# A change to a kernel

A Trainium2 kernel in Tile. Each change is traced through the code before it is run; then its result is given, and at the end why.

## The inputs

From the reference program:

~~~python
D_MODEL = 1024
BATCH = 1
SEQ = 256
DEPTH = 2
N_META = 16
HEAD_DIM = 64
A_Q_HEADS = D_MODEL // HEAD_DIM
A_KV_HEADS = A_Q_HEADS // 4
IDX_HEADS = 8
IDX_DIM = 64
B_HEADS = D_MODEL // HEAD_DIM
D_FF = 4 * D_MODEL
BLOCK = 128
TOPK_MAX = 256
ROPE_THETA = 10000.0
EPS = 1e-6
N_A = DEPTH // 2
N_B = DEPTH - N_A
A_Q_W = A_Q_HEADS * HEAD_DIM
A_KV_W = A_KV_HEADS * HEAD_DIM
IDX_Q_W = IDX_HEADS * IDX_DIM
A_SPLITS = (A_Q_W, A_Q_W + A_KV_W, A_Q_W + 2 * A_KV_W,
            A_Q_W + 2 * A_KV_W + IDX_Q_W, A_Q_W + 2 * A_KV_W + IDX_Q_W + IDX_DIM)
A_IN_W = A_SPLITS[-1] + IDX_HEADS
B_W = B_HEADS * HEAD_DIM
KV_IN_W = 2 * B_W + B_HEADS
N_MIXERS = 2
N_CONV_LAYERS = (DEPTH + N_MIXERS - 1) // N_MIXERS
N_ATTN_LAYERS = DEPTH // N_MIXERS
CONV_WIDTH = 3
ATT_HEADS = 8
ATT_HEAD_DIM = D_MODEL // (2 * ATT_HEADS)
Q_BLOCK = 128
PEER_HEADS = 8
PEER_KEYS = 128
PEER_N_EXPERTS = PEER_KEYS * PEER_KEYS
PEER_TOPK = 16
PEER_QK_DIM = 256
PEER_HALF = PEER_QK_DIM // 2
def setup_inputs(seed=0):
    out = dict(first_inputs(seed))
    for name, value in second_inputs(seed + 1).items():
        if name != "x":
            out[name + "_2"] = value
    return out
def setup_inputs(seed=0):
    import zlib
    import numpy as np
    out = dict(_drawn_inputs(seed))
    spreads = {}
    factors = {'a_q_gain': 8.0,
     'a_k_gain': 8.0,
     'kv_norm': 6.09,
     'kv_k_gain': 8.0,
     'b_q_gain': 8.0,
     'attn_subln_g_2': 23.29}
    for name, (base, spread) in spreads.items():
        noise = np.random.default_rng([zlib.crc32(name.encode()), seed]).standard_normal(out[name].shape)
        drawn = base * np.exp(spread * noise) if base else spread * noise
        out[name] = __import__('jax').numpy.asarray(drawn.astype(out[name].dtype))
    for name, factor in factors.items():
        out[name] = (out[name] * factor).astype(out[name].dtype)
    return out
~~~

## The kernel

This version passes the check below. Parts that the changes do not touch are left out, as marked.

~~~python
import math
from contextlib import ExitStack
import numpy as np
from ml_dtypes import bfloat16
import concourse.bass as bass
import concourse.tile as tile
from concourse import mybir
F32 = mybir.dt.float32
F32R = mybir.dt.float32r
BF = mybir.dt.bfloat16
F16 = mybir.dt.float16
U32 = mybir.dt.uint32
# ... lines 13 to 15 left out
AX = mybir.AxisListType
# ... lines 17 to 20 left out
D = 1024
# ... lines 22 to 31 left out
GATHER = (32, 32)
# ... lines 33 to 44 left out
def _const_layout():
    off = 0
    for name, n in (("ident", 128), ("swap", 128), ("dup_i", 128), ("dup_s", 128), ("cos", T),
                    ("sin", T), ("cb", 128), ("nc01", 128), ("hsel", 32), ("hselT", 512), ("iota", 128), ("one", 16), ("oneT", 512),
# ... lines 49 to 53 left out
def _constants():
# ... lines 55 to 87 left out
    put("iota", np.broadcast_to(np.arange(128, dtype=np.float32), (128, 128)))
# ... lines 89 to 136 left out
def _qkv_order():
    order = []
    for h in range(8):
        order += [128 * h, D + 128 * h]
        if 0 < h < 6:
            order.append(2 * D + 128 * (h - 1))
    return order + [2 * D + 128 * h for h in range(5, 8)]
def arrays(i):
# ... lines 145 to 155 left out
    q, k, v, qi, ki, wi = np.split(w, [1024, 1280, 1536, 2048, 2112], axis=1)
    o["w_in"] = _tiles(np.concatenate([_pad(np.concatenate([ki, wi], 1), 128), qi, k, v[:, :128], q[:, qo],
                                v[:, 128:]], 1))
    o["w_ao"] = _half_tiles(i["a_w_out"][0][qo])
    for l in range(2):
        o[f"w1_{l}"] = _tiles(i["mlp_w1"][l])
        o[f"w2_{l}"] = _tiles(i["mlp_w2"][l])
    kv = i["kv_w"]
    o["w_fox"] = _tiles(np.concatenate(
        [_pad(kv[:, 2048:], 128)] +
        [kv[:, :512], i["b_w_q"][0][:, :512], kv[:, 1024:1536], i["b_w_q"][0][:, 512:], kv[:, 512:1024],
         kv[:, 1536:2048]], 1))
    wc = i["conv_w_in_2"][0]
    o["w_conv"] = _tiles(np.concatenate(
        [wc[:, q + m:q + m + 128] for m in range(0, D, 128) for q in (D, 2 * D, 0)], 1))
    o["w_co"] = _half_tiles(i["conv_w_out_2"][0])
    wa = i["attn_w_qkv_2"][0]
    o["w_qkv"] = _tiles(np.concatenate(
        [wa[:, q:q + 128] for q in _qkv_order()], 1))
    o["w_do"] = _half_tiles(i["attn_w_o_2"][0])
    for l in range(2):
        for s in range(2):
            o[f"ada_{l}{s}"] = i["ada_w_2"][l, s].T.reshape(24, 128, D)
        o[f"w_pq{l}"] = _tiles(i["peer_w_q_2"][l])
        o[f"sk{l}"] = i["peer_sub_keys_2"][l].transpose(2, 0, 1).reshape(128, 256)
        o[f"u{l}"] = i["peer_u_2"][l].reshape(128, 128, 8, 128).transpose(1, 3, 2, 0).reshape(128, 128, 1024)
        o[f"v{l}"] = i["peer_v_2"][l].reshape(128, 128, 1024)
        o[f"ur{l}"] = i["peer_u_2"][l].reshape(16384, 1024)
    o["w_bo"] = _half_tiles(i["b_w_out"][0])
    return {n: np.ascontiguousarray(a) for n, a in o.items()}
class Weights:
    def __init__(self, k, plan, raw_bufs):
# ... lines 188 to 194 stand in the diff
        self.loaded = self.done = self.ready = self.used = 0
        self.raws, self.parts = {}, {}
    def widen(self, stack, stages=(), count=0, raw=True):
        self.split[1] = self.k.pool("split3", 1, stack=stack)
        self.held[1].clear()
# ... lines 200 to 206 stand in the diff
    def slot(self, c):
        return int(c < self.limit and c % 3 == 2)
    def free(self, c):
        slot = self.slot(c)
# ... lines 211 to 218 stand in the diff
            slot = self.raw_slot(self.loaded)
# ... lines 220 to 226 stand in the diff
    def take(self):
        t, slot = self.raws.pop(self.done)
        self.done += 1
        self.room[slot] += 1
        return t
    def prep(self):
        nc = self.k.nc
        raw = self.take()
        slot = self.slot(self.ready)
        self.held[slot].append(self.ready)
        pool = self.split[slot]
        hi = pool.tile([128, 1024], F32R, name="whi")
        lo = pool.tile([128, 1024], F32R, name="wlo")
        nc.scalar.copy(hi, raw)
        nc.vector.tensor_sub(lo, raw, hi)
        self.parts[self.ready] = hi, lo
        self.ready += 1
        self.load()
    def next(self, ready=3):
        while self.ready < self.used + ready and self.done < len(self.plan) and self.free(self.ready):
            self.prep()
        t = self.parts.pop(self.used)
        self.used += 1
        return t
class Carved:
    def __init__(self, rows):
        self.rows, self.row, self.rings = rows, 0, {}
    def tile(self, shape, dt, name, bufs=1):
        n = math.prod(shape[1:])
        if name not in self.rings:
            bufs *= 2
            r = -(-n // self.rows.shape[2])
            self.rings[name] = [self.rows[:, self.row + i * r:self.row + i * r + r].rearrange("p r t -> p (r t)")
                                for i in range(bufs)]
            self.row += r * bufs
        ring = self.rings[name]
        ring.append(ring.pop(0))
        return ring[-1][:shape[0], :n]
# ... lines 265 to 267 left out
class Kernel:
    def __init__(self, ctx, tc, a, out):
# ... lines 270 to 272 left out
        self.sg = None
# ... lines 274 to 278 left out
    def drain(self):
        if self.bg is not None:
# ... lines 281 to 283 left out
    def pool(self, name, bufs, space=None, stack=None):
        kw = {} if space is None else {"space": space}
        return (stack or self.ctx).enter_context(self.tc.tile_pool(name=name, bufs=bufs, **kw))
    def bank(self, tag="g"):
        ring = self.rings[tag]
        n = ring[0]
        ring.append(ring.pop(0))
        return self.psum.tile([128, 512], F32, name=f"{tag}{n}", tag=f"bank{n}")
    def phase(self, **banks):
        self.rings, n = {}, 0
        for tag, count in banks.items():
            self.rings[tag] = list(range(n, n + count))
            n += count
# ... lines 297 to 302 left out
    def at(self, d, f, *args):
        self.later.setdefault(self.clock + d, []).append((f, args))
    def step(self):
        self.clock += 1
        for f, args in self.later.pop(self.clock, ()):
            f(*args)
        if self.bg is not None:
            self.credit += self.rate
            while self.credit >= 1:
                self.credit -= 1
                if next(self.bg, self) is self:
                    self.bg_done = True
    def tick(self):
        if self.sg is not None:
            self.scredit += self.srate
            while self.scredit >= 1:
                self.scredit -= 1
                next(self.sg, None)
    def flush(self):
        while self.later:
# ... lines 323 to 330 left out
    def project_two(self, x, n0, n):
        nc = self.nc
        zs = [self.bank(), self.bank()]
        ws = [self.w.next(ready=2), self.w.next(ready=1)]
        for k in range(KT):
            for z, w in zip(zs, ws):
# ... lines 337 to 341 left out
        self.made.append(zs[1])
        return zs[0]
    def project(self, x, n0, n, chunks=1):
        if self.made:
            self.step()
            return self.made.pop(0)
# ... lines 348 to 363 left out
        self.psum = self.pool("psum", 1, PSUM)
# ... lines 365 to 384 left out
    def setup_lambda(self, pool):
# ... lines 386 to 388 left out
        raw = pool.tile([128, T], F32, name="acc", bufs=2)
        nc.sync.dma_start(raw[:, :256], self.a["lam"])
        lv = raw[:, :256].rearrange("p (a b d) -> p a b d", a=2, b=2)
        nc.vector.tensor_mul(lp, lv[:, :, 0], lv[:, :, 1])
        nc.vector.tensor_reduce(lam[:, 0:2], lp, axis=AX.X, op=ALU.add)
        nc.scalar.activation(lam[:, 0:2], lam[:, 0:2], AF.Exp)
        nc.vector.tensor_sub(lam[:, 2:3], lam[:, 1:2], lam[:, 0:1])
        nc.vector.tensor_scalar(lam[:, 3:4], lam[:, 2:3], -LAMBDA_INIT, None, op0=ALU.add)
    def prod(self, out, w, x, n0, n, first=True, last=True):
        nc = self.nc
        for k in range(KT):
            wk = w[0][:, k * 128:(k + 1) * 128]
            nc.tensor.matmul(out, wk, x[0][:, k, n0:n0 + n], start=first and k == 0, stop=False)
            nc.tensor.matmul(out, wk, x[1][:, k, n0:n0 + n], start=False, stop=False)
# ... lines 403 to 414 left out
    def square_sum(self, acc, k, src):
# ... lines 416 to 420 left out
        sq = self.wk.tile([128, T], F32, name="sq", bufs=3)
        nc.scalar.activation(sq[:, :n], src, AF.Square)
        nc.vector.tensor_add(acc, acc, sq[:, :n])
    def mean_eps(self, out, acc, eps=EPS):
# ... lines 425 to 427 left out
        self.nc.vector.tensor_scalar(out, b[:, :n], 1.0 / D, eps, op0=ALU.mult, op1=ALU.add)
    def rsqrt(self, out, v):
        nc = self.nc
        sh = list(v.shape)
        y = self.wk.tile(sh, F32, name="rq_y", bufs=2)
        t = self.wk.tile(sh, F32, name="rq_t", bufs=2)
# ... lines 434 to 436 left out
        nc.vector.scalar_tensor_tensor(out, t, 1.5, y, op0=ALU.add, op1=ALU.mult)
    def head_sums(self, st, m, z, nm=4):
        nc = self.nc
        n = z.shape[-1]
        sq = self.wk.tile([128, T], F32, name="sq", bufs=3)
        nc.scalar.activation(sq[:, :n], z, AF.Square)
        self.at(1, lambda: nc.tensor.matmul(st[:8, :n], self.hsel[:, m], sq[:, :n], start=m == 0, stop=m == nm - 1))
    def head_rsqrt(self, out, st, ep):
        n = ep.shape[-1]
        v = self.wk.tile([8, n], F32, name="hv", bufs=2)
        self.nc.vector.scalar_tensor_tensor(v, st[:8, :n], 1.0 / HD, ep, op0=ALU.mult, op1=ALU.add)
# ... lines 448 to 453 left out
    def out_half(self, x, half, n, add, post=None):
        nc = self.nc
        for c in range(4):
# ... lines 457 to 466 left out
            for j in range(2):
                add(2 * c + j, zs[j][:, :n])
                if post:
                    post(2 * c + j)
    def add_to(self, n0):
        def add(m, z):
            hs = self.h[:, m, n0:]
            self.nc.vector.tensor_add(hs, z, hs)
        return add
    def dsa(self, post):
        nc = self.nc
        with ExitStack() as es:
# ... lines 479 to 482 left out
            self.w.load(1)
            self.load_x(2, 4)
            self.w.load(1)
# ... lines 486 to 488 left out
            self.w.load()
# ... lines 490 to 509 left out
            def rope_out(u, w, rows, mi, msw, dst):
# ... lines 511 to 513 left out
                nc.scalar.copy(dst, out[:, :T])
# ... lines 515 to 530 left out
            def indexer_keys(u, w):
# ... lines 532 to 534 left out
                for lo in range(2):
                    nc.scalar.copy(ki[lo * 64:lo * 64 + 64, lo], out[lo * 64:lo * 64 + 64, :T])
# ... lines 537 to 554 left out
            def scores(i):
# ... lines 556 to 561 left out
                for h in range(0, 8, 2):
                    for j, lg in enumerate((logit(h), logit(h + 1))):
# ... lines 564 to 568 left out
                        else:
                            nc.vector.scalar_tensor_tensor(acc[:, :sk], rl[:, :sk], wh, acc[:, :sk],
                                                           op0=ALU.mult, op1=ALU.add)
                    yield
                nc.vector.tensor_add(acc[:, t0:sk], acc[:, t0:sk], ct["cb"])
                for j in range(TOPK // 8):
# ... lines 575 to 577 left out
                    if j % 2 == 1:
                        yield
                nc.vector.tensor_scalar(nm[i][:, :sk], acc[:, :sk], -2e38, None, op0=ALU.is_gt)
                nc.vector.tensor_tensor(nm[i][:, t0:sk], nm[i][:, t0:sk], self.nc01, op=ALU.max)
                yield
# ... lines 583 to 600 left out
            def both():
                yield from scores(0)
                yield from scores(1)
            def values(m):
# ... lines 605 to 607 left out
                def value():
# ... lines 609 to 611 left out
                    nc.scalar.copy(vv[:, 0:2, m * 128:m * 128 + 128],
                                   b[:, :256].rearrange("p (c d) -> p c d", c=2))
                    nc.scalar.copy(vv[:16, 2, m * 128:m * 128 + 128], b[:16, 256:384])
# ... lines 615 to 620 left out
            def logits(u, rr, buf):
# ... lines 622 to 624 left out
                mx, sm, ps = buf
# ... lines 626 to 628 left out
                nc.vector.tensor_reduce(mx[:, rr:rr + 1], lg[:, :sk], axis=AX.X, op=ALU.max)
                rc = rq[a][:, i, 2 * rr + lo:2 * rr + lo + 1]
                nc.vector.scalar_tensor_tensor(mx[:, rr:rr + 1], mx[:, rr:rr + 1], -1.0, rc, op0=ALU.mult,
                                               op1=ALU.mult)
                nc.scalar.activation(ps[:, rr, :sk], lg[:, :sk], AF.Exp, bias=mx[:, rr:rr + 1], scale=rc,
                                     accum_out=sm[:, rr:rr + 1])
                if rr == 3:
                    nc.vector.reciprocal(sm, sm)
# ... lines 637 to 642 left out
            def attend(a):
# ... lines 644 to 652 left out
                yield
                meta = self.dsa_meta(pw, a, qq, kz, vv, rq[a], oh, ol)
                yield from self.attention(pw, [(i, g) for i in range(2) for g in (2 * a, 2 * a + 1)],
# ... lines 656 to 682 left out
    def attention(self, pw, units, logits, value_product, finish, side=None):
        nc = self.nc
        sums = {}
        def bufs():
            return (pw.tile([128, 4], F32, name="mx", bufs=3), pw.tile([128, 4], F32, name="sm", bufs=4),
                    pw.tile([128, 4, T], F32, name="ps", bufs=2))
        buf = bufs()
        for rr in range(4):
            logits(units[0], rr, buf)
            yield
        o = None
        for n, u in enumerate(units):
# ... lines 695 to 704 left out
            for c in range(4):
                if more:
                    logits(units[n + 1], c, buf)
                if c < nch:
# ... lines 709 to 716 left out
                    else:
                        nc.scalar.copy(pt[:w], b[:w])
                    pts.append((pt, w))
# ... lines 720 to 723 left out
                yield
            if side is not None:
                next(side, None)
            if n % 2 == 1:
                finish(u, o, rb)
                yield
        if side is not None:
            for _ in side:
                yield
    def spread_sums(self, pw, sms):
        nc = self.nc
        rp = self.bank()
        for rr in range(4):
            for lo in range(2):
                nc.tensor.matmul(rp[lo * 64:lo * 64 + 64, rr * 128:rr * 128 + 128],
                                 sms[lo][:, rr:rr + 1].to_broadcast([128, 64]), self.ident, start=True, stop=True)
        rb = pw.tile([128, 512], F32, name="rbc", bufs=2)
        nc.scalar.copy(rb, rp)
        return rb
    def finish_heads(self, pw, o, rb, oh, ol, m0, t0):
        nc = self.nc
        on = pw.tile([128, 4, 128], F32, name="on", bufs=2)
        for a in range(0, 4, 2):
# ... lines 747 to 749 left out
            nc.scalar.copy(oh[:, d[0], d[1]], on[:, m])
            nc.vector.tensor_sub(ol[:, d[0], d[1]], on[:, m], oh[:, d[0], d[1]])
    def dsa_meta(self, pw, a, qq, kz, vv, rq, oh, ol):
# ... lines 753 to 761 left out
        nc.vector.tensor_mul(ls[:n], l3, rq[:n, 2, :, None].to_broadcast([n, 8, n]))
        mx = pw.tile([128, 2, 8], F32, name="mmx", bufs=1)
        nc.vector.tensor_reduce(mx[:n, 0], ls[:n], axis=AX.X, op=ALU.max)
        nc.vector.tensor_sub(ls[:n], ls[:n], mx[:n, 0, :, None].to_broadcast([n, 8, n]))
        nc.scalar.activation(ls[:n], ls[:n], AF.Exp)
        nc.vector.tensor_reduce(mx[:n, 1], ls[:n], axis=AX.X, op=ALU.add)
        nc.vector.reciprocal(mx[:n, 1], mx[:n, 1])
        nc.vector.tensor_mul(ls[:n], ls[:n], mx[:n, 1, :, None].to_broadcast([n, 8, n]))
        yield
# ... lines 771 to 774 left out
        nc.scalar.copy(pt[:n], tp[:n, :128])
        yield
# ... lines 777 to 783 left out
        nc.scalar.copy(oh[:, 4 * a:4 * a + 4, 0:n], o3)
        nc.vector.tensor_sub(ol[:, 4 * a:4 * a + 4, 0:n], o3, oh[:, 4 * a:4 * a + 4, 0:n])
        yield
# ... lines 787 to 793 left out
    def mlp(self, inp, n0, n, post, units):
        nc = self.nc
        x, acc, _ = inp
        with ExitStack() as es:
# ... lines 798 to 803 left out
            def factor():
                self.mean_eps(rs2, acc)
                nc.vector.reciprocal(rs2, rs2)
# ... lines 807 to 834 left out
    def fox(self, inp, post):
        nc = self.nc
        x, xq, acc, _ = inp
        with ExitStack() as es:
# ... lines 839 to 855 left out
            def gates():
# ... lines 857 to 860 left out
                nc.vector.tensor_scalar(f, f, self.v("fb")[:16], None, op0=ALU.add)
# ... lines 862 to 865 left out
                nc.vector.tensor_tensor_scan(c, self.ones[:16, 0:1].to_broadcast([16, T]), e, 0.0, op0=ALU.mult,
                                             op1=ALU.add)
# ... lines 868 to 878 left out
            def heads(dst, x, nn, half):
                hst = None
                for m in range(4):
                    z = self.project(x, 0, nn)
                    if hst is None:
                        hst = self.bank("st")
                    nc.scalar.copy(dst[:, 4 * half + m], z[:, :nn])
# ... lines 886 to 898 left out
            def value(m, vt):
# ... lines 900 to 902 left out
                nc.scalar.copy(vv[:, 0:2, m * 128:m * 128 + 128], b[:, :256].rearrange("p (c d) -> p c d", c=2))
                nc.scalar.copy(vv[:NM, 2, m * 128:m * 128 + 128], b[:NM, 256:384])
            def logits(u, b, buf):
                i, j = u
                t0, sk = NM + 128 * i, NM + 128 * i + 128
                mx, sm, ps = buf
# ... lines 909 to 912 left out
                nc.tensor.matmul(o, sel[:, 1, h:h + 1].to_broadcast([80, 128]), cp[:, :sk], start=True, stop=False)
                nc.tensor.matmul(o, cp[:, t0:t0 + 128], sel[:, 0, h:h + 1].to_broadcast([80, sk]),
# ... lines 915 to 917 left out
                nc.vector.tensor_reduce(mx[:, b:b + 1], o, axis=AX.X, op=ALU.max, negate=True)
                nc.scalar.activation(ps[:, b, :sk], o, AF.Exp, bias=mx[:, b:b + 1], accum_out=sm[:, b:b + 1])
                if b == 3:
                    nc.vector.reciprocal(sm, sm)
# ... lines 922 to 930 left out
            def attend(half):
                yield from self.attention(pw, [(i, j) for i in range(2) for j in (2 * half, 2 * half + 1)],
# ... lines 933 to 965 left out
    def ada_steps(self, pool, units):
# ... lines 967 to 970 left out
        for n, j in units:
            m = pool.tile([128, 8], F32, name="ada_m", bufs=2)
            for t in range(8):
                raw = pool.tile([128, D], F32, name="ada_raw", bufs=2)
                nc.sync.dma_start(raw, self.a[f"ada_{n // 2}{n % 2}"][8 * j + t])
                yield
                self.tc.keep_in_program_order(
                    nc.vector.tensor_tensor_reduce(raw, raw, silu, 1.0, 0.0, op0=ALU.mult, op1=ALU.add,
# ... lines 979 to 981 left out
            nc.vector.scalar_tensor_tensor(self.mods[:, n, 8 * j:8 * j + 8], m, 0.0 if j == 0 else 1.0, bias,
                                           op0=ALU.add, op1=ALU.add)
# ... lines 984 to 988 left out
    def side(self, gen, rate):
        self.sg, self.srate, self.scredit = gen, rate, 0
    def side_end(self):
        for _ in self.sg or ():
            pass
        self.sg = None
# ... lines 995 to 1008 left out
    def modulated(self, x, n, m):
# ... lines 1010 to 1015 left out
        t = self.wk.tile([128, S], F32, name="mt", bufs=2)
        if m % 4 == 3:
            nc.vector.tensor_scalar(t, xs, sc, sh, op0=ALU.mult, op1=ALU.add)
            nc.scalar.activation(x[0][:, m, :S], xs, AF.Identity, scale=sc, bias=sh)
        else:
            nc.scalar.activation(t, xs, AF.Identity, scale=sc, bias=sh)
            nc.scalar.copy(x[0][:, m, :S], t)
        nc.vector.tensor_sub(x[1][:, m, :S], t, x[0][:, m, :S])
    def residual(self, n, z):
        nc = self.nc
        co = self.wk.tile([128, 16], F32, name="co", bufs=1)
        nc.scalar.copy(co[:, 0:1], z[:, 0:1])
# ... lines 1028 to 1032 left out
        def tile(m):
            xs = self.h[:, m, NM:]
            nc.scalar.activation(xs, xs, AF.Identity, scale=co[:, m:m + 1], bias=co[:, 8 + m:9 + m])
        for m in range(KT):
            self.at(1 + m, tile, m)
    def gated(self, n):
        def add(m, z):
            xs = self.h[:, m, NM:]
            for part, t0 in z if isinstance(z, tuple) else ((z, 0),):
                o = xs[:, t0:t0 + part.shape[1]]
                self.nc.vector.scalar_tensor_tensor(o, part, self.mods[:, n, 16 + m:17 + m], o, op0=ALU.mult,
                                                    op1=ALU.add)
        return add
    def norm_tiles(self, n, inp=None):
        nc = self.nc
        st = self.ln = {}
        gate = self.gated(n)
        if inp:
            x, n_in = inp
            cf = self.cf[:, n_in, 0:16].rearrange("p (a k) -> p k a", a=2)
            nc.scalar.copy(x[0][:, :, S:S + 2], cf)
# ... lines 1054 to 1058 left out
        def sums(m):
# ... lines 1060 to 1064 left out
            sq = self.wk.tile([128, T], F32, name="sq", bufs=3)
# ... lines 1066 to 1080 left out
        def add(m, z):
# ... lines 1082 to 1098 left out
        return add
    def stats(self):
# ... lines 1101 to 1108 left out
        nc.vector.scalar_tensor_tensor(t, v, LN_EPS, t, op0=ALU.add, op1=ALU.mult)
        nc.vector.scalar_tensor_tensor(y, t, -3.0, y, op0=ALU.add, op1=ALU.mult)
# ... lines 1111 to 1127 left out
    def right(self, z, d, y):
        nc = self.nc
        ws = self.lnp.tile([128, 2], F32, name="bws", bufs=2)
        u = self.lnp.tile([128, S], F32, name="bu", bufs=2)
        nc.scalar.copy(ws, z[:, S:S + 2])
        nc.vector.scalar_tensor_tensor(u, d, ws[:, 0:1], z[:, :S], op0=ALU.mult, op1=ALU.subtract)
        nc.vector.scalar_tensor_tensor(u, u, 0.5, y, op0=ALU.mult, op1=ALU.mult)
        return u, ws
    def begin(self, inp):
# ... lines 1137 to 1145 left out
        for z in zs:
            o = self.lnp.tile([128, S], F32, name="bo", bufs=4)
            u, ws = self.right(z, d, y)
            nc.scalar.activation(o, u, AF.Identity, bias=ws[:, 1:2])
            self.made.append(o)
# ... lines 1151 to 1164 left out
    def conv(self, inp):
        nc = self.nc
        x, n, _ = inp
        with ExitStack() as es:
# ... lines 1169 to 1175 left out
            for i in range(2):
                t = p1.tile([128, 2 + S], F32, name=f"zp{i}")
                nc.vector.memset(t[:, 0:2], 0.0)
                zps.append(t)
            for m in range(KT):
# ... lines 1181 to 1184 left out
                nc.scalar.copy(gc, z[:, :S])
# ... lines 1186 to 1190 left out
                for i in (1, 2):
                    nc.vector.scalar_tensor_tensor(zc, zp[:, i:i + S], self.v("conv", 8 * i + m), zc, op0=ALU.mult,
                                                   op1=ALU.add)
# ... lines 1194 to 1196 left out
                nc.scalar.copy(oh[:, m], y)
                nc.vector.tensor_sub(ol[:, m], y, oh[:, m])
            self.out_half((oh, ol), 0, S, self.gated(0))
# ... lines 1200 to 1204 left out
    def diff(self, inp):
        nc = self.nc
        x, n = inp
        with ExitStack() as es:
# ... lines 1209 to 1225 left out
            for i in range(2):
                t = p1.tile([2, 8, S], BF, name=f"al{i}")
                nc.scalar.dma_start(t.rearrange("p h s -> p (h s)"), self.a["alibi"][2 * i:2 * i + 2])
                al.append(t)
            kzs = []
            for i in range(3):
                t = p1.tile([128, 2, S], F32, name=f"dkz{i}")
                nc.gpsimd.memset(t, 0.0)
                kzs.append(t)
# ... lines 1235 to 1237 left out
            def logits(h, q, kz):
                for i in range(2):
# ... lines 1240 to 1247 left out
                    mx = pw.tile([128, 2], F32, name="dmx", bufs=4)
                    sm = pw.tile([128, 2], F32, name="dsm", bufs=4)
                    ps = pw.tile([128, 2, S], F32, name="dps", bufs=4)
                    nc.vector.tensor_reduce(mx, l3[:, :, :sk], axis=AX.X, op=ALU.max, negate=True)
                    for p in range(2):
                        nc.scalar.activation(ps[:, p, :sk], l3[:, p, :sk], AF.Exp, bias=mx[:, p:p + 1],
                                             accum_out=sm[:, p:p + 1])
                    nc.vector.reciprocal(sm, sm)
# ... lines 1256 to 1260 left out
            def weights(h):
                for i in range(2):
# ... lines 1263 to 1269 left out
                    nc.scalar.copy(at[:, :i + 1].rearrange("p a t -> p (a t)"), b[:, :128 * i + 128])
# ... lines 1271 to 1276 left out
            def values(h):
                o = self.bank("o")
                vh = vhs.pop(h)
                for i in range(2):
                    at = ats.pop((h, i))
                    for c in range(i + 1):
                        nc.tensor.matmul(o[:, i * 128:i * 128 + 128], vh[:, c], at[:, c], start=c == 0, stop=c == i)
                nc.scalar.copy(ob[:, h], o[:, :S])
                sq = self.wk.tile([128, T], F32, name="sq", bufs=3)
# ... lines 1286 to 1288 left out
            def norm(h, sq):
# ... lines 1290 to 1295 left out
                if h == g[-1]:
                    v = pw.tile([4, S], F32, name="dv", bufs=2)
                    r = pw.tile([4, S], F32, name="dr", bufs=2)
                    nc.vector.tensor_scalar(v[:n], st[:n, :S], 1.0 / 128, LN_EPS, op0=ALU.mult, op1=ALU.add)
# ... lines 1300 to 1302 left out
            def normed(h, j, r):
# ... lines 1304 to 1307 left out
                nc.scalar.copy(oh[:, h], y)
                nc.vector.tensor_sub(ol[:, h], y, oh[:, h])
            def key(h):
                q = pw.tile([128, S], F32, name="dq", bufs=3)
                u, ws = early()
                nc.scalar.activation(q, u, AF.Identity, bias=ws[:, 1:2])
                if h == 4:
                    self.residual(n, q)
                u, ws = early()
                kz = kzs[h % 3]
                nc.scalar.activation(ws, ws, AF.Copy, scale=HD ** -0.5)
                for p in range(2):
                    r = slice(p * 64, p * 64 + 64)
                    nc.scalar.activation(kz[r, p], u[r], AF.Identity, scale=HD ** -0.5, bias=ws[r, 1:2])
                self.at(2, logits, h, q, kz)
                self.at(4, weights, h)
            def val(h):
                vt = pw.tile([128, S], F32, name="dvt", bufs=2)
                u, ws = early()
                nc.scalar.activation(vt, u, AF.Identity, bias=ws[:, 1:2])
# ... lines 1328 to 1339 left out
            self.out_half((oh, ol), 0, S, self.gated(2))
# ... lines 1341 to 1345 left out
    def peer_route(self, l, x, n_in, it, jt, g1, g2, pool, u_chunk, picked):
        nc = self.nc
        NT = S // 128
        pw = pool
        sk = pw.tile([128, 2, 128], F32, name="sk", bufs=1)
        nc.scalar.dma_start(sk.rearrange("p a n -> p (a n)"), self.a[f"sk{l}"])
        io = pw.tile([128, 16], F16, name="io16", bufs=1)
        nc.vector.tensor_copy(io, self.iota[:, :16])
        scs = {}
        sv = [pw.tile([128, 16, 16], F32, name=f"sv{t}", bufs=1) for t in range(NT)]
        si = [pw.tile([128, 16, 16], U32, name=f"si{t}", bufs=1) for t in range(NT)]
        tss = [pw.tile([128, 8, 16], F32, name=f"ts{t}", bufs=1) for t in range(NT)]
        poss = [pw.tile([128, 8, 16], U32, name=f"pos{t}", bufs=1) for t in range(NT)]
        def best(vals, idx, src):
            nc.vector.max(vals[:, 0:8], src)
            nc.vector.max_index(idx[:, 0:8], vals[:, 0:8], src)
            nc.vector.match_replace(src, vals[:, 0:8], src, -3e38)
            nc.vector.max(vals[:, 8:16], src)
            nc.vector.max_index(idx[:, 8:16], vals[:, 8:16], src)
        def tops():
            for h in range(8):
                sc = scs.pop(h)
                for t in range(NT):
                    for p in range(2):
                        best(sv[t][:, 2 * h + p], si[t][:, 2 * h + p], sc[:, t, p])
                        yield
                    v0, v1 = sv[t][:, 2 * h], sv[t][:, 2 * h + 1]
                    cand = pw.tile([128, 136], F32, name="cand", bufs=2)
                    nc.vector.tensor_scalar(cand[:, 0:16], v1, v0[:, 0:1], None, op0=ALU.add)
                    nc.vector.tensor_add(cand[:, 16:].rearrange("p (r c) -> p r c", c=8),
                                         v0[:, 1:16, None].to_broadcast([128, 15, 8]),
                                         v1[:, None, 0:8].to_broadcast([128, 15, 8]))
                    best(tss[t][:, h], poss[t][:, h], cand)
                    yield
            for t in reversed(range(NT)):
                yield from choose(t)
        def choose(t):
            s4 = si[t].rearrange("p (h a) k -> p h a k", a=2)
            ts, pos = tss[t], poss[t]
# ... lines 1385 to 1394 stand in the diff
            nc.vector.tensor_scalar(r, pos, 3, None, op0=ALU.logical_shift_right)
            nc.vector.tensor_scalar(c, pos, 7, None, op0=ALU.bitwise_and)
            ra = pw.tile([128, 8, 16], F16, name="ra", bufs=1)
            cb = pw.tile([128, 8, 16], F16, name="cb", bufs=1)
            rf = pw.tile([128, 8, 16], F32, name="rf", bufs=1)
            cf = pw.tile([128, 8, 16], F32, name="cf", bufs=1)
            yield
            nc.vector.tensor_copy(rf, r)
            nc.vector.tensor_copy(cf, c)
            e = pw.tile([128, 8, 16], F32, name="e", bufs=1)
# ... lines 1405 to 1410 stand in the diff
                sf = pw.tile([128, 8, 16], F16, name="sf", bufs=1)
                nc.vector.tensor_copy(sf, s4[:, :, half])
                pick = pw.tile([128, 128], F32, name=f"pick{half}", bufs=1)
                for hh in range(0, 8, 4):
                    oh = pw.tile([128, 4, 16, 16], F16, name="oh", bufs=1)
                    nc.vector.tensor_tensor(oh, io[:, None, None, :].to_broadcast([128, 4, 16, 16]),
                                            place[:, hh:hh + 4, :, None].to_broadcast([128, 4, 16, 16]), op=ALU.is_equal)
                    yield
                    nc.vector.tensor_mul(oh, oh, sf[:, hh:hh + 4, None, :].to_broadcast([128, 4, 16, 16]))
                    nc.vector.tensor_reduce(pick[:, hh * 16:hh * 16 + 64].rearrange("p (h k) -> p h k", h=4), oh,
                                            axis=AX.X, op=ALU.add)
                    yield
                picks.append(pick)
            if t == NT - 1:
                picked(picks, ts)
            b = self.bank("f")
            for n, src in enumerate((picks[0], picks[1], ts.rearrange("p h k -> p (h k)"))):
                nc.tensor.transpose(b[:, n * 128:n * 128 + 128], src, self.ident)
            nt = min(128, it.shape[1] - t * 128)
            o = slice(t * 128, t * 128 + nt)
            def twice(n):
                return b[:, n * 128:n * 128 + nt, None].to_broadcast([128, nt, 2])
            nc.scalar.copy(it[:, o], twice(0))
            nc.scalar.copy(jt[:, o], twice(1))
            nc.scalar.activation(g1[:, o], twice(2), AF.Copy, scale=1024.0)
            nc.vector.scalar_tensor_tensor(g2[:, o], b[:, 256:256 + nt], 1024.0, g1[:, o, 0], op0=ALU.mult, op1=ALU.subtract)
            yield
        banks = {}
        def score(hp, q):
# ... lines 1440 to 1445 left out
            if p == 1:
                sc = scs[h] = pw.tile([128, NT, 2, 128], F32, name="sc", bufs=3)
                nc.scalar.copy(sc, banks.pop(h))
        for hp in range(16):
            z = self.project(x, 0, S)
            if hp == 2:
                self.residual(n_in, z)
            q = pw.tile([128, S], F32, name="q", bufs=2)
            nc.scalar.copy(q, z[:, :S])
            self.at(1, score, hp, q)
            for _ in range(PER_Q):
                u_chunk()
            if hp == 1:
                self.background(tops(), 6 / (2 + 2 * PER_Q))
    def peer(self, l, inp):
        nc = self.nc
        x, n_in = inp
        NJ, GB, J3 = 128, 4, 96
        G, NROW, EARLY = GATHER[l], 3, 16
        ND, NG = S - G, G // 16
        with ExitStack() as es:
            self.phase(g=4, f=4)
            with ExitStack() as s1:
                p0 = self.pool("pe0", 1, stack=s1)
                SA = p0.tile([128, J3, ND], F32, name="SA")
                it = p0.tile([128, ND, 2], F16, name="it")
                jt = p0.tile([128, ND, 2], F16, name="jt")
                g1 = p0.tile([128, ND, 2], F16, name="g1")
                g2 = p0.tile([128, ND], F32, name="g2")
# ... lines 1475 to 1481 stand in the diff
                    nc.vector.scalar_tensor_tensor(e, picks[0], 128.0, picks[1], op0=ALU.mult, op1=ALU.add)
                    for src, dst, dt in ((e, ei, I32), (ts.rearrange("p h k -> p (h k)"), eg, F32)):
                        d = self.dram.tile([G, 128], dt, name=f"d{l}{dt}")
                        nc.gpsimd.dma_start(d, src[128 - G:])
                        for g in range(NG):
                            nc.gpsimd.dma_start(dst[:, g], d[16 * g:16 * g + 16].rearrange("t (h k) -> (t h) k", h=8))
                def u_chunk():
                    j = done[0]
                    z = self.project(x, 0, ND)
                    tg = gated[0]
                    s = SA[:, j] if j < J3 else SB[:, j - J3]
# ... lines 1493 to 1499 stand in the diff
                with ExitStack() as s2:
                    self.lnp = self.wk = self.pool("pel", 1, stack=s2)
                    self.begin(inp)
# ... lines 1503 to 1509 stand in the diff
                        if self.bg_done:
                            self.bg = None
                    self.flush_tails()
                    assert self.w.used >= self.w.limit
                p3 = self.pool("pe3", 1, stack=s1)
                SB = p3.tile([128, NJ - J3, ND], F32, name="SB")
                gp = self.pool("gp", 1, stack=s1)
                hsel = gp.tile([128, 16], F32, name="hsel")
                nc.vector.tensor_reduce(hsel, self.ident.rearrange("p (t h) -> p t h", h=8), axis=AX.X, op=ALU.add)
                xr = gp.tile([128, NG, D], F32, name="xr")
                out = []
                def token_rows(g):
                    t0 = ND + 16 * g
                    r = gp.tile([128, D], F32, name="row", bufs=NROW)[:16]
                    for half in range(2):
                        b = self.bank("f")
                        for k in range(4):
                            for part in range(2):
                                nc.tensor.matmul(b[:16, k * 128:k * 128 + 128], x[part][:, 4 * half + k, t0:t0 + 16],
                                                 idr, start=k + part == 0, stop=k == 3 and part == 1,
                                                 skip_group_check=True)
                        nc.scalar.copy(r[:, half * 512:half * 512 + 512], b[:16])
                    self.at(1, token_heads, g, r)
                def token_heads(g, r):
                    for half in range(2):
                        b = self.bank("f")
                        o = slice(half * 512, half * 512 + 512)
                        nc.tensor.matmul(b, hselT.rearrange("p t h -> p (t h)"), r[:, o], start=True, stop=True)
                        nc.scalar.copy(xr[:, g, o], b)
                def gathered():
# ... lines 1540 to 1543 left out
                    def fetch(n):
                        if n < len(jobs):
                            p, g, k = jobs[n]
                            got[n] = t = gp.tile([128, D], F32, name="row", bufs=NROW)
                            nc.gpsimd.indirect_dma_start(out=t[:], out_offset=None, in_=rows[p][:, :],
                                                         in_offset=bass.IndirectOffsetOnAxis(ap=ei[:, g, k:k + 1], axis=0))
                    def total(g):
                        for m in range(KT):
                            nc.tensor.matmul(out[m][:, 2 * ND + 16 * g:2 * ND + 16 * g + 16],
# ... lines 1553 to 1556 left out
                    for n, (p, g, k) in enumerate(jobs):
                        fetch(n + NROW - 1)
                        t = got.pop(n)
                        if p == 0:
                            pin(nc.vector.tensor_tensor_reduce(t, t, xr[:, g], 1.0, 0.0, op0=ALU.mult, op1=ALU.add,
                                                               accum_out=dots[:, g, k:k + 1]))
                            if k == 15:
                                nc.scalar.activation(dots[:, g], dots[:, g], AF.Gelu)
                            if k == 1 and g > 0:
                                nc.vector.tensor_mul(dots[:, g - 1], dots[:, g - 1], eg[:, g - 1])
                        else:
                            if k == 0 and g == 0:
                                nc.vector.tensor_mul(dots[:, NG - 1], dots[:, NG - 1], eg[:, NG - 1])
                            if k == 0:
                                acc[g] = xr[:, g]
                                pin(nc.vector.tensor_scalar(acc[g], t, dots[:, g, 0:1], None, op0=ALU.mult))
                            else:
                                pin(nc.vector.scalar_tensor_tensor(acc[g], t, dots[:, g, k:k + 1], acc[g], op0=ALU.mult,
                                                                   op1=ALU.add))
                            if k == 1 and g > 0:
                                total(g - 1)
                        yield
                    yield
                    total(NG - 1)
                    yield
                s3 = s1.enter_context(ExitStack())
                pact = self.pool("pact", 2, stack=s3)
                pw = self.pool("pew", 2, stack=s3)
                idr = pw.tile([128, 128], F32R, name="idr", bufs=1)
                nc.vector.tensor_copy(idr, self.ident)
                hselT = pw.tile([16, 16, 8], F32, name="hselT", bufs=1)
                nc.vector.tensor_copy(hselT, self.ident[:16, 0:16, None].to_broadcast([16, 16, 8]))
                def gates():
                    for t0 in range(0, ND, GB):
                        oi, oj, o1, o2 = (pw.tile([128, GB, 128], F16, name=n, bufs=2) for n in ("oi", "oj", "o1", "o2"))
                        def row(v):
# ... lines 1593 to 1600 stand in the diff
                        b = self.bank("f").rearrange("p (t j) -> p t j", t=GB)
                        for t in range(GB):
                            nc.tensor.matmul(b[:, t], oi[:, t], o1[:, t], start=True, stop=False)
                            nc.tensor.matmul(b[:, t], oi[:, t], o2[:, t], start=False, stop=True)
                        n = done[0]
                        for j0, j1, s in ((0, J3, SA), (J3, NJ, SB)):
                            a, z = j0, min(max(n, j0), j1)
                            if z > a:
                                d = s[:, a - j0:z - j0, t0:t0 + GB]
                                nc.vector.scalar_tensor_tensor(d, b[:, :, a:z].rearrange("p t j -> p j t"), 2.0 ** -10, d,
                                                               op0=ALU.mult, op1=ALU.mult)
                            if z < j1:
                                nc.scalar.activation(s[:, z - j0:j1 - j0, t0:t0 + GB],
                                                     b[:, :, z:j1].rearrange("p t j -> p j t"), AF.Copy, scale=2.0 ** -10)
                        gated[0] = t0 + GB
                        yield
                for g in range(NG):
# ... lines 1618 to 1630 stand in the diff
                    add(m, ((out[m][:, 0:ND], 0), (out[m][:, ND:2 * ND], 0), (out[m][:, 2 * ND:2 * ND + G], ND)))
                self.w.widen(s1, count=self.w.used + NJ - self.w.ready, raw=False)
                self.phase(g=8)
                bs = [self.bank() for m in range(KT)]
                out.extend(bs[3:4] + bs[0:3] + bs[4:8])
                self.rings["g"] = [3]
                last = 3 if l else 2
                for j0 in range(NJ - last + 1):
                    if j0 == NJ - 8:
                        self.side_end()
                        inp = (self.xtile("xa"), 2) if l == 0 else None
# ... lines 1642 to 1655 stand in the diff
                        wm = ws[i][part][:, m * 128:m * 128 + 128]
                        n = 2 * ND - part * ND
                        nc.tensor.matmul(o[:, :n], wm, cs[i][:, :n], start=start, stop=stop, skip_group_check=True)
                    if len(js) == 1:
# ... lines 1660 to 1665 stand in the diff
                                for part in range(2):
                                    piece(i, part, m, False, i == last - 1 and part == 1)
                            if m > 0:
                                self.step()
                                added(m - 1)
                added(KT - 1)
                self.flush()
                if l == 1:
                    self.final()
        return inp
    def build(self):
        nc, a = self.nc, self.a
        def w(name):
            return [a[name][j] for j in range(a[name].shape[0])]
        def wv(name):
            return [a[name][:, j] for j in range(a[name].shape[1])]
        def wu(l):
            q, u = w(f"w_pq{l}"), w(f"u{l}")
            return [c for i in range(16) for c in [q[i]] + u[i * PER_Q:(i + 1) * PER_Q]] + u[16 * PER_Q:]
        stages = [
            ("dsa", w("w_in") + w("w_ao")),
            ("mlp0", w("w1_0") + w("w2_0")),
            ("fox", w("w_fox") + w("w_bo")),
            ("mlp1", w("w1_1") + w("w2_1")),
            ("conv", w("w_conv") + w("w_co")),
            ("peer0", wu(0) + wv("v0")),
            ("diff", w("w_qkv") + w("w_do")),
            ("peer1", wu(1) + wv("v1")),
        ]
        self.setup()
        self.w = Weights(self, [c for _, cs in stages for c in cs], 3)
# ... lines 1697 to 1706 left out
        with ExitStack() as es:
            self.first = self.pool("first", 1, stack=es)
            self.wk = self.pool("wk", 2, stack=es)
# ... lines 1710 to 1718 left out
        with ExitStack() as es:
            self.wk = self.pool("wk", 2, stack=es)
# ... lines 1721 to 1736 left out
~~~

## The check

Each version is built for the chip and then run in the instruction-level simulator with its race detector on. The run must end, and the outputs must be finite and agree with the reference within bounds. A version can fail by a data race, a semaphore race, a deadlock, NaN or inf, wrong values, a read of memory that it has not written, or a refusal by the build. The simulator fills memory that was never written with NaN and refuses most reads of bytes that still belong to an earlier tile. Tile gives a tile its slot at its first write; tiles of one tag take their slots in the order in which the code first writes them, while other ready work may be reordered; a deadlock over slots is found when the kernel is built.

## Change 1, to the kernel above

~~~diff
--- before.py
+++ after.py
@@ -188,7 +188,8 @@
         self.k, self.plan = k, plan
         self.raw = [k.pool("raw", raw_bufs), None]
         self.room = [raw_bufs, 0]
-        self.raw_limit = 0
+        self.raws_0 = raw_bufs
+        self.raw_limit, self.raw_ring = 0, (4, 1)
         self.split = [k.pool("split", 2), None]
         self.held = [], []
         self.limit = 0
@@ -200,7 +201,7 @@
         self.limit = self.ready + count + sum(len(c) for n, c in stages)
         if raw:
             self.raw[1] = self.k.pool("raw4", 1, stack=stack)
-            self.room[1] = 1
+            self.room[1], self.raw_ring = 1, (4, 1)
             self.raw_limit = self.done + count + sum(len(c) for n, c in stages)
             if self.loaded:
                 self.load()
@@ -211,8 +212,13 @@
         n = 2 - slot
         held = self.held[slot]
         return len(held) < n or held[-n] < self.used
+    def lengthen(self, pool, n, count):
+        self.raw[1], self.room[1], self.raw_ring = pool, n, (3 + n, n)
+        self.raw_limit = self.used + count
+        self.load()
     def raw_slot(self, c):
-        return int(c < self.raw_limit and c % 4 == 3)
+        ring, n = self.raw_ring
+        return int(c < self.raw_limit and c % ring >= ring - n)
     def load(self, count=100):
         while self.loaded < len(self.plan) and count:
             count -= 1
@@ -220,7 +226,7 @@
             if not self.room[slot]:
                 return
             self.room[slot] -= 1
-            t = self.raw[slot].tile([128, 1024], F32, name="raw")
+            t = self.raw[slot].tile([128, 1024], F32, name="raw", bufs=(self.raws_0, self.raw_ring[1])[slot])
             self.k.nc.sync.dma_start(t, self.plan[self.loaded])
             self.raws[self.loaded] = t, slot
             self.loaded += 1
@@ -1385,10 +1391,8 @@
             mx = pw.tile([128, 8], F32, name="mx", bufs=1)
             nc.vector.tensor_copy(mx, ts[:, :, 0])
             nc.vector.tensor_sub(ts, ts, mx[:, :, None].to_broadcast([128, 8, 16]))
+            yield
             nc.scalar.activation(ts, ts, AF.Exp)
-            nc.vector.tensor_reduce(mx, ts, axis=AX.X, op=ALU.add)
-            nc.vector.reciprocal(mx, mx)
-            nc.vector.tensor_mul(ts, ts, mx[:, :, None].to_broadcast([128, 8, 16]))
             yield
             r = pw.tile([128, 8, 16], U32, name="r", bufs=1)
             c = pw.tile([128, 8, 16], U32, name="c", bufs=1)
@@ -1405,6 +1409,10 @@
             nc.vector.tensor_scalar(ra, rf, -1.0, 0.0, op0=ALU.add, op1=ALU.max)
             nc.vector.tensor_scalar(e, rf, 1.0, 8.0, op0=ALU.is_equal, op1=ALU.mult)
             nc.vector.tensor_add(cb, cf, e)
+            yield
+            nc.vector.tensor_reduce(mx, ts, axis=AX.X, op=ALU.add)
+            nc.vector.reciprocal(mx, mx)
+            nc.vector.tensor_mul(ts, ts, mx[:, :, None].to_broadcast([128, 8, 16]))
             yield
             picks = []
             for half, place in ((0, ra), (1, cb)):
@@ -1475,7 +1483,7 @@
                 ei = p0.tile([128, NG, 16], I32, name="ei")
                 eg = p0.tile([128, NG, 16], F32, name="eg")
                 dots = p0.tile([128, NG, 16], F32, name="dots")
-                iof = p0.tile([128, GB, 128], F16, name="iof")
+                iof = p0.tile([128, 128], F16, name="iof")
                 done, gated = [0], [0]
                 def picked(picks, ts):
                     e = pr.tile([128, 128], I32, name="e32", bufs=1)
@@ -1493,7 +1501,10 @@
                     if tg < ND:
                         nc.scalar.activation(s[:, tg:], z[:, tg:ND], AF.Gelu)
                     if tg:
-                        y = pact.tile([128, ND], F32, name="act", bufs=2)
+                        if tg < ND:
+                            y = pact.tile([128, ND], F32, name="act", bufs=2)
+                        else:
+                            y = (it, jt)[j % 2].rearrange("p t a -> p (t a)").bitcast(F32)
                         nc.scalar.activation(y[:, :tg], z[:, :tg], AF.Gelu)
                         nc.vector.tensor_mul(s[:, :tg], y[:, :tg], s[:, :tg])
                     done[0] += 1
@@ -1503,7 +1514,7 @@
                     self.w.widen(s2, count=60)
                     pr = self.pool("per", 1, stack=s2)
                     self.iota = self.const(pr, "iota")
-                    nc.vector.tensor_copy(iof, self.iota[:, None, :].to_broadcast([128, GB, 128]))
+                    nc.vector.tensor_copy(iof, self.iota)
                     self.peer_route(l, x, n_in, it, jt, g1, g2, pr, u_chunk, picked)
                     while self.bg is not None:
                         u_chunk()
@@ -1593,8 +1604,9 @@
                             return v[:, t0:t0 + GB, None, :].to_broadcast([128, GB, 64, 2])
                         def pairs(v):
                             return v.rearrange("p t (n a) -> p t n a", a=2)
-                        nc.vector.tensor_tensor(pairs(oi), pairs(iof), row(it), op=ALU.is_equal)
-                        nc.vector.tensor_tensor(pairs(oj), pairs(iof), row(jt), op=ALU.is_equal)
+                        io = pairs(iof[:, None, :].to_broadcast([128, GB, 128]))
+                        nc.vector.tensor_tensor(pairs(oi), io, row(it), op=ALU.is_equal)
+                        nc.vector.tensor_tensor(pairs(oj), io, row(jt), op=ALU.is_equal)
                         nc.vector.tensor_mul(pairs(o1), pairs(oj), row(g1))
                         for t in range(GB):
                             nc.scalar.activation(o2[:, t], oj[:, t], AF.Copy, scale=g2[:, t0 + t:t0 + t + 1])
@@ -1618,13 +1630,22 @@
                     self.at(1 + g, token_rows, g)
                 u_chunk()
                 self.background(gates(), ND / GB / (NJ - done[0]) * 1.1)
-                while done[0] < NJ:
+                while gated[0] < ND:
                     if NJ - done[0] == EARLY * 4:
                         self.side(gathered(), 0.25)
                     u_chunk()
                 self.drain()
                 s3.close()
                 pw = self.pool("pev", 2, stack=s1)
+                def split(j):
+                    s = SA[:, j] if j < J3 else SB[:, j - J3]
+                    c = pw.tile([128, 2, ND], F32R, name="c", bufs=3)
+                    nc.scalar.copy(c[:, 0], s)
+                    nc.vector.tensor_sub(c[:, 1], s, c[:, 0])
+                    return c.rearrange("p a t -> p (a t)")
+                cs = [split(0)]
+                while done[0] < NJ:
+                    u_chunk()
                 self.wk = self.lnp = Carved(SA)
                 self.srate = (32 * NG + 2 - EARLY) / (NJ - 14)
                 def added(m):
@@ -1642,14 +1663,13 @@
                         add = self.norm_tiles(1 + 2 * l, inp)
                     else:
                         self.tick()
+                    if j0 == 24:
+                        self.w.lengthen(self.wk, 2, NJ - j0)
                     js = range(j0, j0 + 1 if j0 < NJ - last else NJ)
-                    cs, ws = [], []
+                    ws = []
                     for j in js:
-                        s = SA[:, j] if j < J3 else SB[:, j - J3]
-                        c = pw.tile([128, 2, ND], F32R, name="c", bufs=3)
-                        nc.scalar.copy(c[:, 0], s)
-                        nc.vector.tensor_sub(c[:, 1], s, c[:, 0])
-                        cs.append(c.rearrange("p a t -> p (a t)"))
+                        if j < NJ - 1:
+                            cs.append(split(j + 1))
                         ws.append(self.w.next())
                     def piece(i, part, m, start, stop):
                         o = out[m]
@@ -1660,6 +1680,7 @@
                         for part in range(2):
                             for m in range(KT):
                                 piece(0, part, m, j0 == 0 and part == 0, False)
+                        cs.pop(0)
                     else:
                         for m in range(KT):
                             for i in range(last):
~~~

### Trace

1. Hunks in order.
- `Weights.__init__`, `widen`: new `raws_0` and `raw_ring` = (4, 1).
- `lengthen`, `raw_slot`: the side raw slot gets a new pool, n buffers and a ring of 3+n.
- `load`: `bufs=` is passed per slot.
- `choose`, first part: the softmax sum, reciprocal and product leave; a `yield` is put before the Exp.
- `choose`, second part: those three return after `cb`, with a `yield` in front.
- `iof`: [128, GB, 128] becomes [128, 128], broadcast in `gates`.
- `u_chunk`: `y` is a view of `it`/`jt` once `tg == ND`.
- The gate loop ends on `gated[0] < ND`; `split(0)` and the remaining chunks follow `s3.close()`.
- V loop: `lengthen` at j0 = 24, with splits made one ahead.

2. Raw slots. With the default ring (4, 1), `c % 4 >= 3` is the old `c % 4 == 3`. Slot 0 gets `bufs=3`, equal to its pool's count, and slot 1 gets 1. Nothing changes before `lengthen`.

3. `lengthen(self.wk, 2, NJ - j0)` at j0 = 24. Is any carved row still needed? `Carved.tile` doubles bufs to 4; r = ceil(1024/224) = 5, so "raw" covers rows 0 to 19 of `SA`. By then split(0) to split(24) have been emitted, the last in trip 23, so rows 0 to 24 have been read in program order and Tile orders the DMA write after those reads. `raw_limit = used + 104`; 24 `next` calls have been made, so the limit is the end of this stage's V chunks. No carved raw tile serves a later stage. The ring is 5 with residues 3 and 4 on slot 1, room 2 of 4 views. Whether 20 more rows fit beside the norm's carved tiles depends on tiles in left-out lines; the visible one (sq 12) leaves much of 96.

4. `y` in `it`/`jt`. The tile [128, 224, 2] F16 flattens to 448 halves, which bitcast to 224 F32, equal to ND. The branch is taken only when `gated[0]` is 224, by which time the last `gates` trip has emitted its reads of `it` and `jt`. Write after read is tracked. ScalarE writes SBUF and VectorE reads it, which is legal. `pact` is not used after `s3.close()`, because `tg` is then ND.

5. `iof` broadcast: the [128, GB, 128] view with step 0 over GB, regrouped to pairs, gives (t, 64, 2), the same shape as `row`. The values are the same.

6. Splits ahead. `cs` starts with split(0). Trip 0 appends split(1), uses `cs[0]`, pops. Trip 60 appends split(61) and uses split(60). The last trip with last = 3 starts at j0 = 125 holding split(125), appends 126 and 127, and stops at `j < NJ - 1`: three tiles in three bufs. split(0) reads `SA[:, 0]` after all gates have been applied. This closes.

7. `choose` values. The Exp writes `ts`, and the sum, reciprocal and product come before `picked(picks, ts)` and the transposes. Apart from the sum and reciprocal, `mx` is rewritten only by the next `choose`. The values hold. However, the number of yields per call changed. What counts them? `tops` is the background generator, advanced in `step`, and this loop waits for it: `while self.bg is not None: u_chunk()`. So more yields mean more `u_chunk` calls before the gate phase.

8. Count of yields. `tops` gives 8 heads × 2 t × (2 + 1) = 48. The old `choose` gives 1 after the product, 1 after `cf`, 1 after `cb`, 2 × 2 × 2 = 8 in the halves, and 1 at the end: 12. Two calls give 24, total 72; the 73rd `next` sets `bg_done`. The new `choose` gives 14; total 76, ended by the 77th.

9. `PER_Q` is defined in a left-out line, but the code confines it. The background rate is 6/(2 + 2·PER_Q) per step, starting at the end of hp = 1, and each head's 6 yields match 2 + 2·PER_Q projects, one step each.
- PER_Q = 1: rate 1.5; 28 steps give 42 advances, and the other 31 take 21 chunks. Chunks used from the stage's start are 32 + 21 = 53, below the 60 of `widen(s2, count=60)`, so `assert self.w.used >= self.w.limit` would fail in the passing code.
- PER_Q = 3: rate 0.75; 42 advances by hp = 15, then 42 chunks, so done = 48 + 42 = 90 before the gate phase, already beyond the test of step 10.
- PER_Q = 2: rate exactly 1; 42 advances, then 31 chunks; done = 32 + 31 = 63.
Only 2 fits the passing code.

10. Who depends on that count? In the gate loop: `if NJ - done[0] == EARLY * 4: self.side(gathered(), 0.25)`, with 128 − done == 64, an equality at done = 64. Before the change: done 63, then the lone `u_chunk()` makes 64, and the first test is true on the first trip. After it: 77 − 42 = 35 chunks, done = 67, the lone `u_chunk()` makes 68, and 128 − 68 = 60. Later trips give 59, 58 and below. The equality is never met.

11. Is `gathered` started anywhere else? The printed code has this one call in `peer`. `tick` returns when `self.sg` is None, and `side_end` runs `for _ in self.sg or ()`, which is empty. So the gathers, the dot products and `total` are never issued.

12. Consequence. The eight `out` banks are fresh tiles from `self.bank()`. `piece` writes `o[:, :n]` with n = 448 or 224. Columns 448 to 479 are written only by `total`, at `2 * ND + 16 * g`. `added` still reads `out[m][:, 2 * ND:2 * ND + G]` through `add(m, ...)`. Those columns are never written under the new tile; the physical bank held an earlier tile. The Trainium skill's PSUM page says a starting matmul clears only bits and leaves unwritten bytes of the bank with old data, so the first matmul does not supply them. The read is of unwritten or another tile's bytes.

13. Could hidden stepping spare it? The old count would have to be 60 or less at the first test. The visible rates give exactly 64, agreeing with the constant, though lines of `project` and `background` are left out. The remaining `u_chunk` loop after `split(0)` contains no test of its own.

14. Weighing. The raw ring, the `it`/`jt` scratch and the early splits hold on the printed lines. The two extra yields per `choose` push the chunk counter from 64 to 68 past an equality test, so the gathered expert rows for the last 32 tokens would never be computed, on every schedule. The first symptom expected is the read of unwritten PSUM columns in `added`, ahead of any NaN or comparison with the reference.

Verdict before the run: it reads memory that it has not written, or goes out of bounds (chance of passing: 14 in 100).

### Result

The version read memory that it had not written, or went out of bounds.

~~~text
RuntimeError: Attempt to read data for psum tensor g3_16704 (id: 617) accessed memory that's potentially conflicting with
  - g3_6089 (line 297, 
~~~

## Trying a fix

Steps 10 to 12 found this. `g3_16704` is likely `out[0]`, which is `bs[3]` and the first bank `added` reads; `g3_6089` is the bank's earlier tile, and its line 297 is the `psum.tile` line in `bank` after the patch's six added lines. The message is cut there.

~~~diff
--- before.py
+++ after.py
@@ -1631,7 +1631,6 @@
                 u_chunk()
                 self.background(gates(), ND / GB / (NJ - done[0]) * 1.1)
+                self.side(gathered(), 0.25)
                 while gated[0] < ND:
-                    if NJ - done[0] == EARLY * 4:
-                        self.side(gathered(), 0.25)
                     u_chunk()
                 self.drain()
~~~

`gathered` now starts once, after the lone `u_chunk` and before the gate loop, where the passing kernel started it. Its `total` calls write columns 448 to 479 before `added` reads them. If each chunk ticks once, 60 chunks give 15 advances instead of 16; `side_end` drains any remainder. The remaining risk is a hidden fault in the carved raw ring, in the `it`/`jt` views, or in left-out lines. Passing is likely. Chance of passing: 83 in 100.

The patched version passed the check.

The pass confirms that starting `gathered` outside the equality test closes the fault; it does not settle the exact chunk counts, which rest on left-out lines, and the patched version was not run on a chip. The patch cures the fault, keeps all of the change and adds no order between instructions. It gives up only the tie between the start and `EARLY`. The count of 15 advances assumed one tick per chunk, which no printed line shows.

## Why change 1 failed

The deciding rule is the check's own: the simulator refuses most reads of bytes that still belong to an earlier tile, here that of `added`, so every column that `added` reads needs a write under the new tile. Before the change only an exact meeting of two counts ensured that: by the trace's arithmetic, the count at the first test was 64, which is what `EARLY * 4` asks for. A chip would be harmed too, since the last 32 tokens' expert sums are never issued.

The trace in hindsight. Steps 7 to 12 decided it, and the recount agrees: 48 + 2 × 12 = 72 yields became 48 + 2 × 14 = 76, 31 chunks became 35, and 64 became 68. Step 9 rested on `PER_Q` and on `project`, whose lines are left out; it inferred 2 by elimination among 1, 2 and 3, and step 13 admitted that doubt. The patched version starts `gathered` whatever the count and passes, which bears out that it had not been started; the exact counts still rest on the inference. Step 3 left open whether the carved raw rows fit, and the patched version still has `lengthen`, so that doubt is settled in the simulator too.

To carry over. When a change adds or removes yields in a generator that a loop waits for, recount every counter that loop advances, and check whether later work is started by an equality test on that counter.
